# A change to a kernel

A Trainium2 kernel in Tile. Each change is traced through the code before it is run; then its result is given, and at the end why.

## The inputs

From the reference program:

~~~python
D_MODEL = 1024
BATCH = 1
SEQ = 1024
DEPTH = 1
HEAD_DIM = 64
N_ATTN_HEADS = 8
N_GMLP_GROUPS = 8
D_ATTN = N_ATTN_HEADS * HEAD_DIM
D_GMLP = N_GMLP_GROUPS * HEAD_DIM
D_MIX = D_ATTN + D_GMLP
D_IN = 3 * D_ATTN + 2 * D_GMLP
DILATIONS = ((128, 1), (512, 4), (2048, 16))
ROPE_THETA = 500000.0
ROPE_DIM = HEAD_DIM // 4
CHUNK = 128
D_FF = 2816
CONV_WIDTH = 3
D_PLE = 256
LN_EPS = 1e-5
ALPHA = (2.0 * DEPTH) ** 0.25
BETA = (8.0 * DEPTH) ** -0.25
NEG_INF = -1e30
kernel_name = "hybrid_dilated_attn_gmlp_deepnorm_layer"
_first_inputs = setup_inputs
_narrow_inputs = setup_inputs
~~~

The reference program's inputs, by name, type and shape:

~~~text
x: float32 [1, 1024, 1024]
p: float32 [1, 1, 1024, 256]
positions: int32 [1, 1024]
w_in: float32 [1, 1024, 2560]
ln_z_g: float32 [1, 512]
ln_z_b: float32 [1, 512]
w_s: float32 [1, 8, 128, 128]
b_s: float32 [1, 8, 128]
w_o: float32 [1, 1024, 1024]
ln1_g: float32 [1, 1024]
ln1_b: float32 [1, 1024]
w_ff_a: float32 [1, 1024, 2816]
w_ff_b: float32 [1, 1024, 2816]
conv_w: float32 [1, 3, 2816]
conv_b: float32 [1, 2816]
w_ff_down: float32 [1, 2816, 1024]
ln2_g: float32 [1, 1024]
ln2_b: float32 [1, 1024]
w_ple_gate: float32 [1, 1024, 1024]
b_ple_gate: float32 [1, 1024]
w_ple_in: float32 [1, 256, 1024]
ln3_g: float32 [1, 1024]
ln3_b: float32 [1, 1024]
~~~

## The kernel

This version passes the check below. Parts that the changes do not touch are left out, as marked.

~~~python
import collections
import math
from contextlib import ExitStack
import concourse.bass as bass
import concourse.tile as tile
from concourse import mybir
from concourse._compat import with_exitstack
import concourse._compat as _compat
def _warn_once_fixed(msg, *args, **kwargs):
    kwargs.pop("level", None)
    pass
_compat.warn_once_per_call_stack = _warn_once_fixed
_compat.log.warn_once_per_call_stack = _warn_once_fixed
try:
    import concourse.bass as _b
    _b.log.warn_once_per_call_stack = _warn_once_fixed
except Exception:
    pass
F32 = mybir.dt.float32
F32R = mybir.dt.float32r
I32 = mybir.dt.int32
AF = mybir.ActivationFunctionType
OP = mybir.AluOpType
PSUM = bass.MemoryType.PSUM
DRAM = bass.MemoryType.DRAM
S = 1024
DM = 1024
NT = S // 128
KB = DM // 128
H = 8
DH = 64
DFF = 2816
NF = DFF // 128
NG = NF // 2
DPLE = 256
ALPHA = 2.0 ** 0.25
EPS = 1e-5
NEG = -1e30
INV_FREQ = [1.0, 0.1939227432012558, 0.03760603070259094, 0.007292664609849453,
            0.0014142135623842478, 0.00027424818836152554, 5.3182957344688475e-05,
            1.0313385246263351e-05]
MAGIC = 12582912.0
TWO_PI = (6.28125, 0.0019350051879882812, 3.0199159819567e-07)
PI_CLAMP = 3.1415925
@with_exitstack
def hybrid_layer(ctx, tc, x, xT, pT, pos, w_in, ln_z_g, ln_z_b, w_sT, b_sT, w_o,
# ... lines 47 to 49 left out
    PE, ACT, DVE, POOL, SP = nc.tensor, nc.scalar, nc.vector, nc.gpsimd, nc.sync
    ctx.enter_context(tc.manual_schedule())
    consts = ctx.enter_context(tc.tile_pool(name="consts", bufs=1))
    pool = ctx.enter_context(tc.tile_pool(name="pool", bufs=1))
    small = ctx.enter_context(tc.tile_pool(name="small", bufs=2))
    dram = ctx.enter_context(tc.tile_pool(name="dram", bufs=1, space=DRAM))
    def big(shape, dt, name):
        return pool.tile(shape, dt, name=name, tag="L", bufs=3)
    def page(shape, dt, name):
        return pool.tile(shape, dt, name=name, tag="pg", bufs=24)
    def wpage(shape, dt, name):
        return pool.tile(shape, dt, name=name, tag="w", bufs=12)
    def rawpage(shape):
        return pool.tile(shape, F32, name="raw", tag="raw", bufs=2)
    psR = ctx.enter_context(tc.tile_pool(name="psR", bufs=1, space=PSUM, side="right"))
    psL, n_t, n_d = [], [0], [0]
    def psum_left(name):
        close_psum()
        cm = tc.tile_pool(name=name, bufs=2, space=PSUM)
        psL.extend([cm.__enter__(), cm])
    def close_psum():
        if psL:
            psL[1].__exit__(None, None, None)
            psL.clear()
    def ps1(tag):
        if tag == "T":
            tag = ("D1", "B", "B")[n_t[0] % 3]
            n_t[0] += 1
        if tag == "P":
            return psL[0].tile([128, 512], F32, name=tag, tag=tag, bufs=4)
        if tag in ("S", "O"):
            return psL[0].tile([128, 512], F32, name=tag, tag=tag, bufs=2)
        return psR.tile([128, 512], F32, name=tag, tag=tag, bufs=2 if tag == "B" else 1)
    def psA(name):
        return psL[0].tile([128, 1024], F32, name=name, tag="A", bufs=2)
    def psB(name):
        return ps1("B")
    def psD(name):
        n_d[0] += 1
        return ps1(f"D{(n_d[0] + 1) % 2}")
    def copy(eng, dst, src):
        if eng is ACT:
            ACT.activation(dst, src, AF.Copy)
        else:
            eng.tensor_copy(dst, src)
    def split(hi, lo, src, hi_eng=ACT, lo_eng=DVE):
        copy(hi_eng, hi, src)
        lo_eng.tensor_tensor(lo, src, hi.bitcast(F32), OP.subtract)
    def load_w(src, shape, name, hi_eng=ACT, lo_eng=POOL, parts=1, alloc=wpage):
        raw = rawpage(shape)
        hi = alloc(shape, F32R, name + "h")
        lo = alloc(shape, F32R, name + "l")
        n = shape[1] // parts
        for q in range(parts):
            SP.dma_start(raw[:, q * n:(q + 1) * n], src[:, q * n:(q + 1) * n])
        for q in range(parts):
            sl = slice(q * n, (q + 1) * n)
            split(hi[:, sl], lo[:, sl], raw[:, sl], hi_eng, lo_eng)
        return hi, lo
    def mm3(ps, sh, sl, mh, ml, first, last):
        PE.matmul(ps, sh, mh, start=first, stop=False)
        PE.matmul(ps, sh, ml, start=False, stop=False)
        PE.matmul(ps, sl, mh, start=False, stop=last)
    def bcast(dst, vec, n, eng=SP):
        eng.dma_start(dst, bass.AP(tensor=vec.tensor, offset=vec.offset, ap=[[0, 128], [1, n]]))
        return dst
    ctx.callback(close_psum)
    psum_left("psA1")
    ident = consts.tile([128, 128], F32, name="ident")
    mask = consts.tile([128, S], F32, name="mask")
    posi = consts.tile([128, NT], I32, name="posi")
    inv = consts.tile([128, 8], F32, name="inv")
    bs = consts.tile([128, H], F32, name="bs")
    cw = consts.tile([128, NF, 4], F32, name="cw")
    warm = wpage([128, 512], mybir.dt.bfloat16, "warm")
    DVE.memset(warm, 0.0)
    neghalf = consts.tile([128, 1], F32, name="neghalf")
    POOL.memset(neghalf, -0.5)
    negone = consts.tile([128, 2], F32, name="negone")
    POOL.memset(negone, -1.0)
    cos_t = consts.tile([128, NT, 8], F32, name="cos_t")
    sin_t = consts.tile([128, NT, 8], F32, name="sin_t")
    def ln_stats(src, n, eps=EPS):
        nch = n // 512
        st = small.tile([128, 2, 6], F32, name="st", bufs=2)
        for c in range(nch):
            DVE.bn_stats(st[:, c, :], src[:, c * 512:(c + 1) * 512])
        return ln_rs(st[:, 0:nch, :], eps)
    def ln_rs(st, eps):
        mv = small.tile([128, 2], F32, name="mv", bufs=3)
        DVE.bn_aggr(mv, st)
        rs = small.tile([128, 1], F32, name="rs", bufs=3)
        POOL.tensor_scalar(rs, mv[:, 1:2], eps, None, op0=OP.add)
        POOL.tensor_tensor(rs, rs, neghalf, OP.pow)
        return mv, rs
    def ln_dve(dst, src, mv, rs, g_bc, b_bc):
        DVE.scalar_tensor_tensor(dst, src, mv[:, 0:1], g_bc, op0=OP.subtract, op1=OP.mult)
        DVE.scalar_tensor_tensor(dst, dst, rs[:, 0:1], b_bc, op0=OP.mult, op1=OP.add)
    def ln_act_pool(dst, src, mv, rs, g_bc, b_bc):
        nb = small.tile([128, 1], F32, name="nb", bufs=2)
        DVE.scalar_tensor_tensor(nb, mv[:, 0:1], -1.0, rs, op0=OP.mult, op1=OP.mult)
        ACT.activation(dst, src, AF.Identity, bias=nb[:, 0:1], scale=rs[:, 0:1])
        POOL.tensor_tensor(dst, dst, g_bc, OP.mult)
        POOL.tensor_tensor(dst, dst, b_bc, OP.add)
    x1acc_d = dram.tile([NT, 128, DM], F32, name="x1acc_d")
    x1_d = dram.tile([NT, 128, DM], F32, name="x1_d")
    hid_d = dram.tile([NG, 128, 7, 512], F32, name="hid_d")
    xh = [[None] * 4 for _ in range(2)]
    xl = [[None] * 4 for _ in range(2)]
    def load_x(kh, tp, parts=1):
        raw = page([128, 4, 256], F32, "xraw")
        xh[kh][tp] = page([128, 4, 256], F32R, "xh")
        xl[kh][tp] = page([128, 4, 256], F32R, "xl")
        st = 4 // parts
        for k in range(0, 4, st):
            SP.dma_start(raw[:, k:k + st, :], xT[kh, tp, :, k:k + st, :])
        for k in range(0, 4, st):
            split(xh[kh][tp][:, k:k + st, :], xl[kh][tp][:, k:k + st, :], raw[:, k:k + st, :])
    def xs(a, k, i):
        return a[k // 4][i // 2][:, k % 4, (i % 2) * 128:(i % 2 + 1) * 128]
    class Loader:
        def __init__(self, srcs, shape, name, lo_eng=POOL):
            self.srcs, self.shape, self.name, self.lo_eng = srcs, shape, name, lo_eng
            self.done = []
        def load(self, n=1):
            for _ in range(n):
                self.done.append(load_w(self.srcs[len(self.done)], self.shape, self.name, lo_eng=self.lo_eng))
        def __getitem__(self, k):
            return self.done[k]
    def group(g, lo_eng=DVE):
        return Loader([w_in[g, s] for s in range(4)], [128, 2, 512], "wi", lo_eng)
    W = []
# ... lines 182 to 216 left out
    W = Wu
# ... lines 218 to 220 left out
    def z_norm(i, zz, stats):
        ln_dve(zz, zz, *stats, gbz[:, 0, :], gbz[:, 1, :])
        split(znh[:, i, :], znl[:, i, :], zz)
# ... lines 224 to 236 left out
    def dense_pair(j, W, pa):
        for k in range(KB):
            mh = W[k // 2][0][:, k % 2, :]
            ml = W[k // 2][1][:, k % 2, :]
            for t in range(2):
                i = 2 * j + t
                mm3(pa[:, t * 512:(t + 1) * 512], xs(xh, k, i), xs(xl, k, i), mh, ml, k == 0, k == KB - 1)
            yield
    def run(gen):
        for _ in gen:
            pass
    u = big([128, NT, 512], F32, "u")
    def gmlp(ch):
        for g in range(H):
            ps = (psB if g % 2 else psD)("gps")[:, 0:256]
            psv = ps.rearrange("p (c d) -> p c d", c=4)
            cs, gs = slice(4 * ch, 4 * ch + 4), slice(g * 64, (g + 1) * 64)
            mm3(psv, wsh[:, g, :], wsl[:, g, :], znh[:, cs, gs], znl[:, cs, gs], True, True)
            uv = u[:, cs, gs]
            DVE.scalar_tensor_tensor(uv, psv, bs[:, g:g + 1], uv, op0=OP.add, op1=OP.mult)
            yield
    gms = {}
    def gm_T(i):
        gt = psB("gt")
        for k in range(4):
            PE.transpose(gt[:, k * 128:(k + 1) * 128], u[:, i, k * 128:(k + 1) * 128], ident)
        gm = page([128, 2, 512], F32R, "gm")
        split(gm[:, 0, :], gm[:, 1, :], gt)
        gms[i] = gm
    def wo_mm(ps, a, hf, WO):
        cs = slice(hf * 512, (hf + 1) * 512)
        for k in range(4):
            mm3(ps, a(0, k), a(1, k), WO[k][0][:, cs], WO[k][1][:, cs], k == 0, k == 3)
    WOL = Loader([w_o[4 + k] for k in range(4)], [128, 1024], "wol", DVE)
# ... lines 271 to 303 left out
    def wo_low(i):
        gm = gms.pop(i)
        xr = page([128, DM], F32, "xr")
        ACT.dma_start(xr, x[i * 128:(i + 1) * 128, :])
        for hf in range(2):
            ps = psD("wops")
            wo_mm(ps, lambda hl, k: gm[:, hl, k * 128:(k + 1) * 128], hf, WOL)
            xsl = xr[:, hf * 512:(hf + 1) * 512]
            DVE.scalar_tensor_tensor(xsl, xsl, ALPHA, ps, op0=OP.mult, op1=OP.add)
        if i > 0:
            ACT.dma_start(x1acc_d[i - 1], xrs.pop(i - 1))
        xrs[i] = xr
# ... lines 316 to 330 left out
    for sc in (1024.0, 1.0):
        DVE.tensor_scalar(nn, ang, 1.0 / (2.0 * math.pi * sc), MAGIC, op0=OP.mult, op1=OP.add)
        DVE.tensor_scalar(nn, nn, -MAGIC, None, op0=OP.add)
        for cc in TWO_PI:
            DVE.scalar_tensor_tensor(ang, nn, -cc * sc, ang, op0=OP.mult, op1=OP.add)
    DVE.tensor_scalar(ang, ang, PI_CLAMP, -PI_CLAMP, op0=OP.min, op1=OP.max)
    ACT.activation(sin_t, ang, AF.Sin)
    DVE.tensor_scalar(nn, ang, -1.0, None, op0=OP.mult)
    DVE.tensor_tensor(nn, nn, ang, OP.max)
    DVE.tensor_scalar(nn, nn, -1.0, math.pi / 2, op0=OP.mult, op1=OP.add)
    ACT.activation(cos_t, nn, AF.Sin)
    KE = big([128, 4, S], F32R, "KE")
    KO = big([128, 4, S], F32R, "KO")
    VL = big([128, 4, H, 128], F32R, "VL")
    VP = {}
    def vs(kb):
        if kb < 4:
            return VL[:, kb]
        if kb not in VP:
            VP[kb] = page([128, H, 128], F32R, "VP")
        return VP[kb]
    W = Wv
    Wk = group(1)
    for j in range(4):
# ... lines 355 to 360 left out
        for t in range(2):
            v = vs(2 * j + t)
            split(v[:, :, 0:64], v[:, :, 64:128], pa[:, t * 512:(t + 1) * 512].rearrange("p (h d) -> p h d", h=H))
    def rope(tok, j):
        tv = tok.rearrange("p a (h d) -> p a h d", h=H)
        cb = cos_t[:, 2 * j:2 * j + 2, None, :].to_broadcast([128, 2, H, 8])
        sb = sin_t[:, 2 * j:2 * j + 2, None, :].to_broadcast([128, 2, H, 8])
        r = page([128, 4, 2, H, 8], F32, "rt")
        x1 = tv[:, :, :, 0:8]
        x2 = tv[:, :, :, 8:16]
        POOL.tensor_tensor(r[:, 0], x1, cb, OP.mult)
        POOL.tensor_tensor(r[:, 1], x2, sb, OP.mult)
        POOL.tensor_tensor(r[:, 2], x2, cb, OP.mult)
        POOL.tensor_tensor(r[:, 3], x1, sb, OP.mult)
        POOL.tensor_tensor(x1, r[:, 0], r[:, 1], OP.subtract)
        POOL.tensor_tensor(x2, r[:, 2], r[:, 3], OP.add)
    def tok_T(tok, t, tag="B"):
        kt = ps1(tag)
        for k in range(4):
            PE.transpose(kt[:, k * 128:(k + 1) * 128], tok[:, t, k * 128:(k + 1) * 128], ident)
        return kt.rearrange("p (a b) -> p a b", a=4)
    def k_post(j, tok, t):
        kt = tok_T(tok, t)
        ts = slice((2 * j + t) * 128, (2 * j + t + 1) * 128)
        copy(ACT, KE[0:64, :, ts], kt[0:64])
        copy(ACT, KO[64:128, :, ts], kt[64:128])
        DVE.tensor_tensor(KE[64:128, :, ts], kt[0:64], KE[0:64, :, ts].bitcast(F32), OP.subtract)
        DVE.tensor_tensor(KO[0:64, :, ts], kt[64:128], KO[64:128, :, ts].bitcast(F32), OP.subtract)
    QE, QO, QL = {}, {}, {}
    def q_post(j, t):
# ... lines 391 to 401 left out
        def rest():
            copy(DVE, qe[64:128, :, ts], kt[0:64])
            DVE.tensor_tensor(ql[0:64, :, ts], kt[0:64], qe[0:64, :, ts].bitcast(F32), OP.subtract)
            DVE.tensor_tensor(ql[64:128, :, ts], kt[64:128], qo[64:128, :, ts].bitcast(F32), OP.subtract)
        return rest
    W = Wk
    Wq = group(0)
    post = None
    for j in range(4):
        pa = psA("kps")
        g = dense_pair(j, W, pa)
        if post is not None:
            for t in range(2):
                for _ in range(5 - 3 * t):
# ... lines 416 to 426 left out
    W = Wq
    q_toks = {}
    def q_dense(j):
        tok = page([128, 2, 512], F32, "tok")
        for t in range(2):
            ps = ps1("O") if j == 1 and t == 1 else ps1("D0")
            i = 2 * j + t
            for k in range(KB):
                mm3(ps, xs(xh, k, i), xs(xl, k, i), W[k // 2][0][:, k % 2, :], W[k // 2][1][:, k % 2, :],
                    k == 0, k == KB - 1)
                if k % 2 == 1 and k < KB - 1:
                    yield
            ACT.activation(tok[:, t, :], ps, AF.Copy, scale=0.125)
# ... lines 440 to 453 left out
    WOU = []
    def load_wou():
        for k in range(4):
            raw = rawpage([128, DM])
            hi = wpage([128, DM], F32R, "wouh")
            lo = wpage([128, DM], F32R, "woul")
            WOU.append((hi, lo))
            SP.dma_start(raw, w_o[k])
            if k:
                yield
            for hf in range(2):
                cs = slice(hf * 512, (hf + 1) * 512)
                copy(ACT, hi[:, cs], raw[:, cs])
                yield
                POOL.tensor_tensor(lo[:, cs], raw[:, cs], hi[:, cs].bitcast(F32), OP.subtract)
            if k == 0:
                yield
    unit_state = {}
    mixes = {}
    def unit_PV(I, h, m, pt):
        st = unit_state[I, h]
        if m == 0:
            st["o"] = ps1("O")
        o = st["o"]
        for kb in (2 * m, 2 * m + 1):
            full = kb <= 2 * I
            src = (kb - 2 * m) * 256
            osl = o[:, 0:256] if full else o[:, 128:256]
            wd = 256 if full else 128
            v = vs(kb)[:, h, :]
            for hl in range(2):
                PE.matmul(osl, v, pt[:, hl, src:src + wd], start=kb == 0 and hl == 0,
                          stop=kb == 2 * I + 1 and hl == 1)
    def unit_out(I, h):
        st = unit_state.pop((I, h))
        o = st["o"]
        p, odd = divmod(h, 2)
        if h == 0:
            mixes[I] = wpage([128, 4, 256], F32, "mixf")
        r, r2 = (slice(64, 128), slice(0, 64)) if odd else (slice(0, 64), slice(64, 128))
        ot = small.tile([128, 256], F32, name="ot", bufs=1)
        copy(ACT, ot[r], o[r2, 0:256])
        mix = mixes[I][r, p, :]
        later.append(lambda: DVE.tensor_tensor(mix, o[r, 0:256], ot[r], OP.add))
    x1 = {}
    lnp = []
    def ln1_gen(i, quick):
        xr = x1[i]
        st = small.tile([128, 2, 6], F32, name="st", bufs=2)
        for c in range(2):
            DVE.bn_stats(st[:, c, :], xr[:, c * 512:(c + 1) * 512])
            if not quick:
                yield
        mv = small.tile([128, 2], F32, name="mv", bufs=3)
        DVE.bn_aggr(mv, st)
        rs = small.tile([128, 1], F32, name="rs", bufs=3)
        POOL.tensor_scalar(rs, mv[:, 1:2], EPS, None, op0=OP.add)
        POOL.tensor_tensor(rs, rs, neghalf, OP.pow)
        if quick:
            ln_dve(xr, xr, mv, rs, *lnp)
            SP.dma_start(x1_d[i], xr)
            return
        yield
        nb = small.tile([128, 1], F32, name="nb", bufs=2)
# ... lines 518 to 523 left out
        for par, op in ((lnp[0], OP.mult), (lnp[1], OP.add)):
            for hf in range(2):
# ... lines 526 to 528 left out
                yield
        SP.dma_start(x1_d[i], xr)
    sides = []
    def advance():
        for g in list(sides):
            if next(g, "end") == "end":
                sides.remove(g)
    mix_hl = {}
    def mix_pages():
        return wpage([128, 4, 256], F32R, "mixh"), wpage([128, 4, 256], F32R, "mixl")
    def early_mix(I):
        mh, ml = mix_hl[I] = mix_pages()
        mf = mixes[I]
        copy(ACT, mh[:, 0:3], mf[:, 0:3])
        later.append(lambda: DVE.tensor_tensor(ml[:, 0:3], mf[:, 0:3], mh[:, 0:3].bitcast(F32), OP.subtract))
    def wo_up(I):
        if not lnp:
            lnp.append(bcast(page([128, DM], F32, "g1"), ln1_g, DM))
            lnp.append(bcast(page([128, DM], F32, "b1"), ln1_b, DM))
        mf = mixes.pop(I)
        mh, ml = mix_hl.pop(I, None) or mix_pages()
        for t in range(2):
            xr = x1[2 * I + t] = page([128, DM], F32, "x1")
            SP.dma_start(xr, x1acc_d[2 * I + t])
        for ps in ((slice(3, 4),) if I == 3 else (slice(0, 2), slice(2, 4))):
            copy(ACT, mh[:, ps], mf[:, ps])
            yield "stop"
            DVE.tensor_tensor(ml[:, ps], mf[:, ps], mh[:, ps].bitcast(F32), OP.subtract)
        if I < 3:
            yield "stop"
        for t in range(2):
            xr = x1[2 * I + t]
            ts = slice(t * 128, (t + 1) * 128)
            for hf in range(2):
                cs = slice(hf * 512, (hf + 1) * 512)
                ps = ps1("D1" if I == 3 and hf else "D0")
                for k in range(4):
                    mm3(ps, mh[:, k, ts], ml[:, k, ts], WOU[k][0][:, cs], WOU[k][1][:, cs], k == 0, k == 3)
# ... lines 567 to 571 left out
    def s_chunks(I):
        out = []
        for part in range(2):
            n = (2 * I + part + 1) * 128
            out += [(part, c0, min(512, n - c0), c0 + 512 >= n) for c0 in range(0, n, 512)]
        return out
    def unit_S(I, h, chunk):
        part, c0, w_, last = chunk
        st = unit_state.setdefault((I, h), {})
        n = (2 * I + part + 1) * 128
        p, odd = divmod(h, 2)
        ts = slice(part * 128, (part + 1) * 128)
        q_hi = (QO if odd else QE)[I][:, p, ts]
        K = KO if odd else KE
        r = slice(64, 128) if odd else slice(0, 64)
        q_lo = QL[I][r, p, ts]
        if part == 0 and c0 == 0:
            st["den"] = small.tile([128, 2], F32, name="den", bufs=5)
            st["nmx"] = small.tile([128, 4], F32, name="nmx", bufs=5)
            st["sp"] = page([128, S], F32, "sp")
            st[0] = st["sp"][:, 0:n]
        elif part == 1 and c0 == 0:
            if I < 2:
                st[1] = st["sp"][:, n - 128:2 * n - 128]
            else:
                st["sp2"] = page([128, S], F32, "sp2")
                st[1] = st["sp2"][:, 0:n]
        if I == 0 and part == 1:
            o = st["ps"][:, 128:128 + w_]
        else:
# ... lines 602 to 612 left out
        def ttr():
            DVE.tensor_tensor_reduce(dst, o, mask[:, m0:m0 + w_], op0=OP.add, op1=OP.min,
                                     accum_out=acc, scale=-1.0, scalar=prev)
        return ttr
    def unit_exp(I, h, part):
        st = unit_state[I, h]
        ACT.activation(st[part], st[part], AF.Exp, bias=st["m", part], scale=-1.0,
                       accum_out=st["den"][:, part:part + 1])
    def unit_norm(I, h):
        st = unit_state[I, h]
        rd = small.tile([128, 2], F32, name="rd", bufs=4)
        POOL.tensor_tensor(rd, st["den"], negone, OP.pow)
        for part in range(2):
            POOL.tensor_scalar(st[part], st[part], rd[:, part:part + 1], 1.0, op0=OP.mult, op1=OP.mult)
    def unit_T(I, h, m):
        st = unit_state[I, h]
        pp = ps1("T")
        blocks = [(0, 2 * m), (1, 2 * m)] + ([(0, 2 * m + 1)] if m < I else []) + [(1, 2 * m + 1)]
        for n, (part, kb) in enumerate(blocks):
            PE.transpose(pp[:, n * 128:(n + 1) * 128], st[part][:, kb * 128:(kb + 1) * 128], ident)
        w_ = len(blocks) * 128
        pt = page([128, 2, 512], F32R, "pt")
        copy(ACT, pt[:, 0, 0:w_], pp[:, 0:w_])
        later.append(lambda: DVE.tensor_tensor(pt[:, 1, 0:w_], pp[:, 0:w_], pt[:, 0, 0:w_].bitcast(F32),
                                               OP.subtract))
        return pt
    units = [(I, h) for I in range(4) for h in range(H)]
    pages_of = [1 if I < 2 else 2 for I, h in units]
# ... lines 641 to 643 left out
    def pump(k):
        for _ in range(k):
            while queue:
                r = next(queue[0], "end")
                if r != "end":
                    break
                queue.pop(0)
            if queue and r == "stop":
                return
    def attention(plan):
        slot = 0
# ... lines 655 to 657 left out
        def flush(keep):
            while len(pending) > keep:
                a = pending.pop(0)
                unit_PV(*a)
                if a[2] == a[0]:
                    outs.append(a[:2])
        for n in range(-3, len(units)):
            if n in plan:
                plan[n]()
            news = []
            v = s_ptr
            if v < len(units) and v - n <= 3 and sum(pages_of[max(n, 0):v + 1]) <= 6:
                news = [(v, ch) for ch in s_chunks(units[v][0])]
                s_ptr += 1
            banks = units[n][0] + 1 if n >= 0 else 1
            for m in range(banks):
                take = -(-len(news) // (banks - m))
                ttrs = [unit_S(*units[v], ch) for v, ch in news[:take]]
                for f in ttrs + later:
# ... lines 677 to 681 left out
                for v, ch in news[:take]:
                    if ch[3]:
                        due.append((slot + 1, "e", lambda v=v, p=ch[0]: unit_exp(*units[v], p)))
                        if ch[0] == 1:
                            due.append((slot + 2, "n", lambda v=v: unit_norm(*units[v])))
                news = news[take:]
                if n >= 0:
                    I, h = units[n]
                    pt = unit_T(I, h, m)
                    pending.append((I, h, m, pt))
                    flush(3)
                if posts and slot >= posts[0][0] and posts[0][1] in q_toks:
                    later.append(q_post(*posts.pop(0)[1:]))
                pump(rate[0])
                for o in outs:
# ... lines 697 to 710 left out
    class XOp:
        def __init__(self, alloc):
            self.hl = alloc()
        def dst(self, hl, j):
            cs = slice(j * 128, (j + 1) * 128)
            if len(self.hl) == 1:
                return [(self.hl[0][:, hl, :, cs], slice(0, 4))]
            return [(self.hl[2 * hl + c][:, :, cs], slice(2 * c, 2 * c + 2)) for c in range(2)]
        def mov(self, hl, k):
            if len(self.hl) == 1:
                return self.hl[0][:, hl, k, :]
            return self.hl[2 * hl + k // 2][:, k % 2, :]
    def op_big():
        return [big([128, 2, 4, 512], F32R, "xop")]
    def op_pages(alloc):
        return lambda: [alloc([128, 2, 512], F32R, "xop") for _ in range(4)]
    op_alloc = {"B11": op_big, "B21": op_big, "T2": op_big, "B22": op_pages(wpage),
                "T3": op_pages(page), "T1": op_pages(page), "T4": op_pages(page)}
    xops, tc12, tc34 = {}, {}, {}
    def t_pair(eng, j):
        e, o = x1[2 * j], x1[2 * j + 1]
        t = tc12[j] = page([128, DM], F32, "tc12")
        eng.tensor_tensor(t[:, 0:512], o[:, 0:512], e[:, 0:512], OP.subtract)
        eng.tensor_tensor(t[:, 512:1024], o[:, 512:1024], t[:, 0:512], OP.subtract)
    def t_pair2(eng, j):
        e, o = x1[2 * j], x1[2 * j + 1]
        t = tc34[j] = page([128, DM], F32, "tc34")
        eng.tensor_tensor(t[:, 0:512], o[:, 512:1024], o[:, 0:512], OP.subtract)
        eng.tensor_tensor(t[:, 512:1024], e[:, 512:1024], tc12[j][:, 512:1024], OP.subtract)
    def op_src(op, j):
        if op == "B11":
            return x1[2 * j][:, 0:512]
        if op == "B21":
            return x1[2 * j][:, 512:1024]
        if op == "B22":
            return x1[2 * j + 1][:, 512:1024]
        t = tc12 if op in ("T1", "T2") else tc34
        return t[j][:, 0:512] if op in ("T1", "T3") else t[j][:, 512:1024]
    def op_T(op, j, tag="B", defer=False):
        if op not in xops:
            xops[op] = XOp(op_alloc[op])
        ps = ps1(tag)
        src = op_src(op, j)
        for k in range(4):
            PE.transpose(ps[:, k * 128:(k + 1) * 128], src[:, k * 128:(k + 1) * 128], ident)
        pv = ps.rearrange("p (a b) -> p a b", a=4)
        his, los = xops[op].dst(0, j), xops[op].dst(1, j)
        for hi, sl in his:
            copy(ACT, hi, pv[:, sl])
        def sub():
            for (hi, sl), (lo, _) in zip(his, los):
                DVE.tensor_tensor(lo, pv[:, sl], hi.bitcast(F32), OP.subtract)
        if defer:
            later.append(sub)
        else:
            sub()
    def xt_gen():
        for j in range(2):
            for op in ("B11", "B21"):
                op_T(op, j, tag="S", defer=True)
                yield "stop"
# ... lines 772 to 787 left out
    def at_12():
        pump(20)
        sides.append(wou)
    def at_17():
        while next(wou, "end") != "end":
            pass
        rate[0] = 2
        queue.append(wo_up(0))
    def at_20():
        queue.append(wo_up(1))
    def at_25():
        rate[0] = 1
        queue.append(wo_up(2))
    attention({12: at_12, 17: at_17, 20: at_20, 25: at_25,
               30: lambda: queue.append(xt_gen()), 31: lambda: early_mix(3)})
    pump(100)
    raws = {}
    def load_raw(w, g, e):
        src = w_a if w == 0 else w_b
        r = rawpage([128, DM]) if e == 0 else wpage([128, DM], F32, "wraw")
        SP.dma_start(r, src[2 * g + e])
        raws[w, e] = r
    SEQ = ("A11", "A12", "S2", "S3", "A22", "S1", "S4")
    XOPS = ("B11", "B21", "T2", "T3", "T4", "T1", "B22")
    wops, s24 = {}, {}
    LO, HI = slice(0, 512), slice(512, 1024)
    def prep(q, alloc=None):
        if q >= NG * 14:
            return
        g, r = divmod(q, 14)
        p, w = divmod(r, 2)
        op = SEQ[p]
        alloc = alloc or wpage
        r0, r1 = raws[w, 0], raws.get((w, 1))
        if op == "S2":
            t = s24[w] = page([128, DM], F32, "s24")
            DVE.tensor_tensor(r0[:, LO], r0[:, LO], r1[:, LO], OP.subtract)
            DVE.tensor_tensor(t[:, LO], r1[:, HI], r0[:, LO], OP.subtract)
            DVE.tensor_tensor(t[:, HI], r0[:, HI], t[:, LO], OP.subtract)
            DVE.tensor_tensor(r1[:, LO], r1[:, LO], r1[:, HI], OP.add)
        src = {"A11": (r0, LO), "A12": (r0, HI), "S2": (s24.get(w), LO), "S3": (r0, LO), "A22": (r1, HI),
               "S1": (r1, LO), "S4": (s24.get(w), HI)}[op]
        t = alloc([128, 2, 4, 128], F32R, "wop")
        split(t[:, 0].rearrange("p a b -> p (a b)"), t[:, 1].rearrange("p a b -> p (a b)"), src[0][:, src[1]],
              ACT, POOL)
        wops[q] = t
        if op == "S3" and g + 1 < NG:
            load_raw(w, g + 1, 0)
        if op == "S1" and g + 1 < NG:
            load_raw(w, g + 1, 1)
    banks, ctile, tt = {}, {}, {}
    def eo(t, e):
        return t.rearrange("p (j e c) -> p e j c", e=2, c=128)[:, e]
    def blk(t):
        return t.rearrange("p (j c) -> p j c", c=128)
    def product(q):
        g, r = divmod(q, 14)
        p, w = divmod(r, 2)
        tag = ("P", "P") if p % 2 == 0 else (("D0", "D1") if g == 0 or p == 3 else ("B", "B"))
        bank = banks[p, w] = ps1(tag[w])
        t, x = wops.pop(q), xops[XOPS[p]]
        for k in range(4):
            mm3(bank, t[:, 0, k, :], t[:, 1, k, :], x.mov(0, k), x.mov(1, k), k == 0, k == 3)
    def evac(q):
        g, r = divmod(q, 14)
        p, w = divmod(r, 2)
        if p == 1:
            return
        if p == 0:
            ctile[g, w, 0] = page([128, S], F32, "ct")
        if p == 3:
            ctile[g, w, 1] = page([128, S], F32, "ct")
        c0, c1 = ctile[g, w, 0], ctile.get((g, w, 1))
        bank = blk(banks.pop((p, w)))
        if p == 0:
            copy(ACT, eo(c0, 0), bank)
        if p == 2:
            DVE.tensor_tensor(eo(c0, 1), eo(c0, 0), bank, OP.add)
            DVE.tensor_tensor(eo(c0, 0), eo(c0, 0), blk(banks.pop((1, w))), OP.add)
        if p == 3:
            DVE.tensor_tensor(eo(c1, 1), eo(c0, 1), bank, OP.add)
        if p == 4:
            DVE.tensor_tensor(eo(c1, 0), eo(c1, 1), bank, OP.add)
        if p == 5:
            DVE.tensor_tensor(eo(c1, 1), eo(c1, 1), bank, OP.add)
            DVE.tensor_tensor(eo(c0, 1), eo(c0, 1), bank, OP.add)
        if p == 6:
            DVE.tensor_tensor(eo(c0, 1), eo(c0, 1), bank, OP.add)
    def conv1(g, e):
        f = 2 * g + e
        c = ctile.pop((g, 0, e))
        t = tt[g, e] = page([128, S], F32, "ht")
        ACT.activation(t, c, AF.Identity, bias=cw[:, f, 3:4], scale=cw[:, f, 2:3])
        DVE.scalar_tensor_tensor(t[:, 1:S], c[:, 0:S - 1], cw[:, f, 1:2], t[:, 1:S], op0=OP.mult, op1=OP.add)
        DVE.scalar_tensor_tensor(t[:, 2:S], c[:, 0:S - 2], cw[:, f, 0:1], t[:, 2:S], op0=OP.mult, op1=OP.add)
    def conv2(g, e):
        ACT.activation(tt[g, e], tt[g, e], AF.Gelu)
    def conv3(g, e):
        POOL.tensor_tensor(tt[g, e], tt[g, e], ctile[g, 1, e], OP.mult)
    def hid_out(g):
        t0, t1 = tt.pop((g, 0)), tt.pop((g, 1))
        c0, c1 = ctile.pop((g, 1, 0)), ctile.pop((g, 1, 1))
        DVE.tensor_tensor(blk(c0[:, LO]), eo(t0, 0), eo(t0, 1), OP.subtract)
        DVE.tensor_tensor(blk(c0[:, HI]), eo(t1, 1), blk(c0[:, LO]), OP.subtract)
        DVE.tensor_tensor(blk(c1[:, LO]), eo(t1, 0), blk(c0[:, HI]), OP.subtract)
        DVE.tensor_tensor(blk(c1[:, HI]), eo(t0, 1), eo(t1, 1), OP.add)
        hv = hid_d[g].rearrange("p o (j c) -> p o j c", c=128)
        SP.dma_start(hv[:, 0], eo(t0, 0))
        SP.dma_start(hv[:, 1], eo(t1, 0))
        SP.dma_start(hv[:, 2], eo(t1, 1))
        SP.dma_start(hid_d[g][:, 3:5, :], c0.rearrange("p (a b) -> p a b", a=2))
        SP.dma_start(hid_d[g][:, 5:7, :], c1.rearrange("p (a b) -> p a b", a=2))
    HIDX = {"A11": 0, "A12": 1, "A22": 2, "S3": 3, "S2": 4, "S4": 5, "S1": 6}
    n = 0
    for r in wo_up(3):
        n += 1
        if n == 2:
            for w in range(2):
                load_raw(w, 0, 0)
        if n in (3, 7, 11):
            t_pair(POOL, n // 4)
        if n in (8, 10):
            op_T("B11" if n == 8 else "B21", 2)
        if 12 <= n < 16:
            prep(n - 12, page)
        advance()
    op_T("B11", 3)
    op_T("B21", 3)
    while sides:
        advance()
    psum_left("psP")
    for w in range(2):
        load_raw(w, 0, 1)
    t_pair(DVE, 3)
    first = {3: [("T2", j) for j in range(4)], 4: [("B22", j) for j in range(4)], 5: [("T3", j) for j in range(4)],
             7: [("T4", j) for j in range(4)], 9: [("T1", j) for j in range(4)]}
    todo = collections.defaultdict(list)
    LOOK = 5
    for q in range(NG * 14):
        if q in first:
            for a in first[q]:
                op_T(*a)
            if q == 3:
                for j in range(4):
                    t_pair2(POOL, j)
        product(q)
        if q > 0:
            evac(q - 1)
        for f, *a in todo.pop(q, ()):
            f(*a)
        if q + LOOK >= 4:
            if q == 0:
                prep(4)
            prep(q + LOOK)
        if q % 14 == 0:
            g = q // 14
            for d, f, e in ((12, conv1, 1), (13, conv2, 1), (14, conv3, 1), (14, conv1, 0), (15, conv2, 0),
                            (16, conv3, 0), (18, hid_out, None)):
                todo[q + d].append((f, g) if e is None else (f, g, e))
    evac(NG * 14 - 1)
    for q in sorted(todo):
        for f, *a in todo[q]:
            f(*a)
    DSEQ = ("A11", "A12", "S2", "S4", "S3", "S1", "A22")
    wd0 = []
    for q in range(3):
        wd0.append(big([128, 4, DM], F32, "wd0"))
        n = min(4, NG - 4 * q)
        SP.dma_start(wd0[q][:, 0:n, :], w_down.rearrange("(g e) p n -> e p g n", e=2)[0, :, 4 * q:4 * q + n, :])
    wd1 = []
    for g in range(NG):
        wd1.append(page([128, DM], F32, "wd1"))
        SP.dma_start(wd1[g], w_down[2 * g + 1])
    for i in range(NT):
        x1[i] = page([128, DM], F32, "x1r")
        SP.dma_start(x1[i], x1_d[i])
    aops, bops, araw = {}, {}, {}
    def prep_down(n):
        if n >= 7 * NG:
            return
        p, g = divmod(n, NG)
        if g % 2 == 0:
            m = min(2, NG - g)
            araw[n] = rawpage([128, 2, 512])
            SP.dma_start(araw[n][:, 0:m, :],
                         hid_d[g:g + m].rearrange("g p o n -> p g o n")[:, :, HIDX[DSEQ[p]], :])
            if m == 2:
                araw[n + 1] = araw[n]
        ra = araw.pop(n)[:, g % 2, :]
        A = aops[n] = wpage([128, 2, 512], F32R, "aop")
        split(A[:, 0], A[:, 1], ra, ACT, POOL)
        w0, w1 = wd0[g // 4][:, g % 4, :], wd1[g]
        b11, b12, b21, b22 = w0[:, LO], w0[:, HI], w1[:, LO], w1[:, HI]
        if p == 2:
            DVE.tensor_tensor(b11, b12, b11, OP.subtract)
            src = wpage([128, 512], F32, "t2")
            DVE.tensor_tensor(src, b22, b11, OP.subtract)
            DVE.tensor_tensor(b21, b21, src, OP.subtract)
        elif p == 4:
            DVE.tensor_tensor(b12, b22, b12, OP.subtract)
            src = b12
        else:
            src = (b11, b21, None, b22, None, b11, b21)[p]
        B = bops[n] = wpage([128, 2, 512], F32R, "bop")
        split(B[:, 0], B[:, 1], src)
    DEST = [[(0, 0), (0, 1), (1, 1), (1, 0)], [(0, 0)], [(0, 1), (1, 1), (1, 0)], [(0, 1)], [(1, 1), (1, 0)],
            [(0, 1), (1, 1)], [(1, 0)]]
    touched = set()
    evq = []
    def evac_down(e, hf, j, bank):
        d = x1[2 * j + e][:, HI if hf else LO]
        if (e, hf, j) in touched:
            DVE.tensor_tensor(d, d, bank, OP.add)
        else:
            touched.add((e, hf, j))
            DVE.scalar_tensor_tensor(d, d, ALPHA, bank, op0=OP.mult, op1=OP.add)
    def drain(k):
        for _ in range(min(k, len(evq))):
            evac_down(*evq.pop(0))
    def down_product(p, hook=None):
        tags = ("B", "B", "D0", "D1") if p in (1, 3, 5) else ("P",) * 4
        bank = [ps1(t) for t in tags]
        for g in range(NG):
            n = p * NG + g
            A, B = aops.pop(n), bops.pop(n)
            for j in range(4):
                cs = slice(j * 128, (j + 1) * 128)
                mm3(bank[j], A[:, 0, cs], A[:, 1, cs], B[:, 0], B[:, 1], g == 0, g == NG - 1)
            prep_down(n + 2)
            drain(2)
            if hook:
                hook(g)
        evq.extend((e, hf, j, bank[j]) for e, hf in DEST[p] for j in range(4))
    prep_down(0)
    prep_down(1)
    for p in range(6):
        down_product(p)
    wgh = [big([128, 4, DM], F32R, "wgh0"), big([128, 4, DM], F32R, "wgh1")]
    wgl0 = big([128, 4, DM], F32R, "wgl0")
    wg = []
    def load_gate(k):
        raw = wpage([128, DM], F32, "graw")
        SP.dma_start(raw, w_gate[k])
        hi = wgh[k // 4][:, k % 4, :]
        lo = wgl0[:, k, :] if k < 4 else wpage([128, DM], F32R, "wgl")
        split(hi, lo, raw, ACT, DVE if k % 2 else POOL)
        wg.append((hi, lo))
    plw, plp = [], []
    g2 = bcast(page([128, DM], F32, "g2"), ln2_g, DM, SP)
    b2 = bcast(page([128, DM], F32, "b2"), ln2_b, DM, SP)
    x2T = {}
    def x2_T(i, split_banks=False):
        x2h = page([128, KB, 128], F32R, "x2h")
        x2l = page([128, KB, 128], F32R, "x2l")
        if split_banks:
            pts = [ps1("B"), ps1("B")]
        else:
            pt = psA("x2p")
            pts = [pt[:, 0:512], pt[:, 512:1024]]
        for k in range(KB):
            PE.transpose(pts[k // 4][:, (k % 4) * 128:(k % 4 + 1) * 128], x1[i][:, k * 128:(k + 1) * 128], ident)
        if split_banks:
            for c in range(2):
                split(x2h[:, 4 * c:4 * c + 4, :], x2l[:, 4 * c:4 * c + 4, :],
                      pts[c].rearrange("p (a b) -> p a b", a=4))
        else:
            split(x2h, x2l, pt.rearrange("p (a b) -> p a b", a=KB))
        x2T[i] = (x2h, x2l)
    def gate(i, nxt, mid):
        x2h, x2l = x2T.pop(i)
        ts = slice(i * 128, (i + 1) * 128)
        last = nxt is None
        th = page([128, DM], F32, "th")
        pieces = [slice(0, 512), slice(512, 768), slice(768, 1024)] if last else [slice(0, 512), slice(512, 1024)]
        st = small.tile([128, 3, 6], F32, name="st3", bufs=1)
        for n, cs in enumerate(pieces):
            w_ = cs.stop - cs.start
            pp = psB("pp")[:, 0:w_]
            for k in range(2):
                mm3(pp, plp[k][0][:, ts], plp[k][1][:, ts], plw[k][0][:, cs], plw[k][1][:, cs], k == 0, k == 1)
            ps = psD("gps2")[:, 0:w_]
            for k in range(KB):
                mm3(ps, x2h[:, k, :], x2l[:, k, :], wg[k][0][:, cs], wg[k][1][:, cs], k == 0, k == KB - 1)
            t = th[:, cs]
            DVE.tensor_tensor(t, ps, bg[:, cs], OP.add)
            ACT.activation(t, t, AF.Tanh, scale=0.5)
            DVE.scalar_tensor_tensor(t, t, 1.0, pp, op0=OP.add, op1=OP.mult)
            DVE.scalar_tensor_tensor(t, x1[i][:, cs], 2.0 * ALPHA, t, op0=OP.mult, op1=OP.add)
            if n == 0:
                if not last:
                    x2_T(nxt)
                if mid:
                    mid()
            DVE.bn_stats(st[:, n, :], t)
        mv, rs = ln_rs(st[:, 0:len(pieces), :], 4.0 * EPS)
        if not last:
            ln_act_pool(th, th, mv, rs, g3, b3)
            SP.dma_start(out[i * 128:(i + 1) * 128, :], th)
            return
        a, b, c = pieces
        for cs in (c, a, b):
            DVE.scalar_tensor_tensor(th[:, cs], th[:, cs], mv[:, 0:1], g3[:, cs], op0=OP.subtract, op1=OP.mult)
        POOL.tensor_scalar(th[:, c], th[:, c], rs[:, 0:1], 1.0, op0=OP.mult, op1=OP.mult)
        POOL.tensor_tensor(th[:, c], th[:, c], b3[:, c], OP.add)
        for cs in (a, b):
            DVE.scalar_tensor_tensor(th[:, cs], th[:, cs], rs[:, 0:1], b3[:, cs], op0=OP.mult, op1=OP.add)
            SP.dma_start(out[i * 128:(i + 1) * 128, cs], th[:, cs])
        ACT.dma_start(out[i * 128:(i + 1) * 128, c], th[:, c])
    def ln2(i):
        mv, rs = ln_stats(x1[i], DM)
        return lambda: ln_dve(x1[i], x1[i], mv, rs, g2, b2)
    order = [0, 2, 4, 6, 1, 3, 5, 7]
    rests = []
    def hook(g):
        nonlocal bg, g3, b3
        if 1 <= g < 9:
            load_gate(g - 1)
        if g in (1, 4):
            rests.append(ln2(order[g // 3]))
        if g in (2, 5):
            rests.pop()()
        if g == 6:
            bg = bcast(page([128, DM], F32, "bg"), b_gate, DM)
            plw.append(load_w(w_ple[0], [128, 1024], "wp", alloc=page))
        if g == 7:
            x2_T(0, True)
        if g == 8:
            plw.append(load_w(w_ple[1], [128, 1024], "wp", alloc=page))
        if g == 9:
            for k in range(2):
                plp.append(load_w(pT[k], [128, S], "pt", alloc=page))
    bg = g3 = b3 = None
    down_product(6, hook)
    drain(99)
    psum_left("psA3")
    g3 = bcast(rawpage([128, DM]), ln3_g, DM)
    b3 = bcast(rawpage([128, DM]), ln3_b, DM)
    for n, i in enumerate(order):
        nxt = order[n + 1] if n + 1 < NT else None
        gate(i, nxt, ln2(order[n + 2]) if n + 2 < NT else None)
def kernel(**inputs):
    import numpy as np
    import concourse.bacc as bacc
    from concourse.bass_utils import run_bass_kernel_spmd
    a = {k: np.asarray(v) for k, v in inputs.items()}
    lay = {}
    x = a["x"][0]
    lay["x"] = x
    lay["xT"] = x.T.reshape(2, 4, 128, 4, 256).transpose(0, 3, 2, 1, 4)
    lay["pT"] = a["p"][0, 0].T.reshape(2, 128, S)
    lay["pos"] = a["positions"][0].reshape(NT, 128).T
    lay["w_in"] = a["w_in"][0].reshape(4, 2, 128, 5, 512).transpose(3, 0, 2, 1, 4)
    lay["ln_z_g"] = a["ln_z_g"][0]
    lay["ln_z_b"] = a["ln_z_b"][0]
    lay["w_sT"] = a["w_s"][0].transpose(2, 0, 1)
    lay["b_sT"] = a["b_s"][0].T
    lay["w_o"] = a["w_o"][0].reshape(8, 128, DM)
    lay["ln1_g"] = a["ln1_g"][0]
    lay["ln1_b"] = a["ln1_b"][0]
    lay["w_a"] = a["w_ff_a"][0].reshape(KB, 128, NF, 128).transpose(2, 1, 0, 3)
    lay["w_b"] = a["w_ff_b"][0].reshape(KB, 128, NF, 128).transpose(2, 1, 0, 3)
    cw = np.concatenate([a["conv_w"][0], a["conv_b"]], axis=0)
    lay["conv"] = cw.reshape(4, NF, 128).transpose(2, 1, 0)
    lay["w_down"] = a["w_ff_down"][0].reshape(NF, 128, DM)
    lay["ln2_g"] = a["ln2_g"][0]
    lay["ln2_b"] = a["ln2_b"][0]
    lay["w_gate"] = a["w_ple_gate"][0].reshape(KB, 128, DM)
    lay["b_gate"] = a["b_ple_gate"][0]
    lay["w_ple"] = a["w_ple_in"][0].reshape(2, 128, DM)
    lay["ln3_g"] = a["ln3_g"][0]
    lay["ln3_b"] = a["ln3_b"][0]
    col = np.arange(S)
    delta = (7 - col // 128)[None, :] * 128 + np.arange(128)[:, None] - (col % 128)[None, :]
    cnt = ((delta >= 0) & (delta <= 128)).astype(np.int64)
    cnt = cnt + ((delta >= 0) & (delta <= 512) & (delta % 4 == 0))
    cnt = cnt + ((delta >= 0) & (delta <= 2048) & (delta % 16 == 0))
# ... lines 1164 to 1169 left out
    for name, v in lay.items():
        v = np.ascontiguousarray(v)
        arrays[f"in_{name}_dram"] = v
        args[name] = nc.dram_tensor(f"in_{name}_dram", v.shape, mybir.dt.from_np(v.dtype),
                                    kind="ExternalInput").ap()
    args["out"] = nc.dram_tensor("out_0_dram", (S, DM), F32, kind="ExternalOutput").ap()
# ... lines 1176 to 1180 left out
~~~

## The check

Each version is built for the chip and then run in the instruction-level simulator with its race detector on. The run must end, and the outputs must be finite and agree with the reference within bounds. A version can fail by a data race, a semaphore race, a deadlock, NaN or inf, wrong values, a read of memory that it has not written, or a refusal by the build. The simulator fills memory that was never written with NaN and refuses most reads of bytes that still belong to an earlier tile. Tile gives a tile its slot at its first write; tiles of one tag take their slots in the order in which the code first writes them, while other ready work may be reordered; a deadlock over slots is found when the kernel is built. The race detector takes semaphore waits and drains, with what follows from them, as order. Queue order serves between TensorE's matmuls and transposes, except in the row-tile case below; on another engine it does not order a compute instruction's write after an earlier compute instruction's read, whatever the distance. It also counts as data races, when nothing orders them, two engines on one PSUM bank and 32-partition quadrant, reads included; two matmuls from different row tiles of one tiling mode into one bank and quadrant; and two Pool instructions in which different Q7 cores both read or both write the same 16 partitions, the cores being counted from each operand's start partition. A wait on an engine's compute instruction covers its earlier compute instructions. Most reads of SBUF or PSUM bytes last written under another tensor's name are refused, padding included.

## Change 1, to the kernel above

~~~diff
--- before.py
+++ after.py
@@ -919,6 +919,61 @@
     for w in range(2):
         load_raw(w, 0, 1)
     t_pair(DVE, 3)
+    DSEQ = ("A11", "A12", "S2", "S4", "S3", "S1", "A22")
+    wd0, wd1 = [], []
+    aops, bops, araw = {}, {}, {}
+    def load_wd0(q):
+        wd0.append(big([128, 4, DM], F32, "wd0"))
+        for g in range(4 * q, min(4 * q + 4, NG)):
+            SP.dma_start(wd0[q][:, g % 4, :], w_down[2 * g])
+    def load_wd1(n):
+        for g in range(len(wd1), min(len(wd1) + n, NG)):
+            wd1.append(page([128, DM], F32, "wd1"))
+            SP.dma_start(wd1[g], w_down[2 * g + 1])
+    def load_x1(n):
+        for i in range(len(x1r), min(len(x1r) + n, NT)):
+            x1r.append(i)
+            x1[i] = page([128, DM], F32, "x1r")
+            SP.dma_start(x1[i], x1_d[i])
+    x1r = []
+    starts = [(p, g) for p in range(7) for g in range(0, NG, 2)]
+    def fetch():
+        if not starts:
+            return
+        p, g = starts.pop(0)
+        m = min(2, NG - g)
+        r = rawpage([128, 2, 512])
+        SP.dma_start(r[:, 0:m, :], hid_d[g:g + m].rearrange("g p o n -> p g o n")[:, :, HIDX[DSEQ[p]], :])
+        for c in range(m):
+            araw[p * NG + g + c] = r
+    def prep_down(n):
+        if n >= 7 * NG:
+            return
+        p, g = divmod(n, NG)
+        ra = araw.pop(n)[:, g % 2, :]
+        A = aops[n] = wpage([128, 2, 512], F32R, "aop")
+        split(A[:, 0], A[:, 1], ra, ACT, POOL)
+        if g % 2 or g == NG - 1:
+            fetch()
+        w0 = wd0[g // 4][:, g % 4, :]
+        b11, b12 = w0[:, LO], w0[:, HI]
+        if p:
+            b21, b22 = wd1[g][:, LO], wd1[g][:, HI]
+        if p == 2:
+            DVE.tensor_tensor(b11, b12, b11, OP.subtract)
+            src = wpage([128, 512], F32, "t2")
+            DVE.tensor_tensor(src, b22, b11, OP.subtract)
+            DVE.tensor_tensor(b21, b21, src, OP.subtract)
+        elif p == 4:
+            DVE.tensor_tensor(b12, b22, b12, OP.subtract)
+            src = b12
+        else:
+            src = b11 if p in (0, 5) else b22 if p == 3 else b21
+        B = bops[n] = wpage([128, 2, 512], F32R, "bop")
+        split(B[:, 0], B[:, 1], src)
+    swap = {2: lambda: load_wd0(0), 4: lambda: load_wd0(1), 6: lambda: load_wd0(2), 8: lambda: load_wd1(4),
+            9: fetch, 10: lambda: (load_wd1(4), fetch()), 11: lambda: prep_down(0),
+            12: lambda: load_wd1(3), 13: lambda: prep_down(1)}
     first = {3: [("T2", j) for j in range(4)], 4: [("B22", j) for j in range(4)], 5: [("T3", j) for j in range(4)],
              7: [("T4", j) for j in range(4)], 9: [("T1", j) for j in range(4)]}
     todo = collections.defaultdict(list)
@@ -930,6 +985,8 @@
             if q == 3:
                 for j in range(4):
                     t_pair2(POOL, j)
+        if q >= 14 * (NG - 1) and q % 14 in swap:
+            swap[q % 14]()
         product(q)
         if q > 0:
             evac(q - 1)
@@ -944,52 +1001,6 @@
             for d, f, e in ((12, conv1, 1), (13, conv2, 1), (14, conv3, 1), (14, conv1, 0), (15, conv2, 0),
                             (16, conv3, 0), (18, hid_out, None)):
                 todo[q + d].append((f, g) if e is None else (f, g, e))
-    evac(NG * 14 - 1)
-    for q in sorted(todo):
-        for f, *a in todo[q]:
-            f(*a)
-    DSEQ = ("A11", "A12", "S2", "S4", "S3", "S1", "A22")
-    wd0 = []
-    for q in range(3):
-        wd0.append(big([128, 4, DM], F32, "wd0"))
-        n = min(4, NG - 4 * q)
-        SP.dma_start(wd0[q][:, 0:n, :], w_down.rearrange("(g e) p n -> e p g n", e=2)[0, :, 4 * q:4 * q + n, :])
-    wd1 = []
-    for g in range(NG):
-        wd1.append(page([128, DM], F32, "wd1"))
-        SP.dma_start(wd1[g], w_down[2 * g + 1])
-    for i in range(NT):
-        x1[i] = page([128, DM], F32, "x1r")
-        SP.dma_start(x1[i], x1_d[i])
-    aops, bops, araw = {}, {}, {}
-    def prep_down(n):
-        if n >= 7 * NG:
-            return
-        p, g = divmod(n, NG)
-        if g % 2 == 0:
-            m = min(2, NG - g)
-            araw[n] = rawpage([128, 2, 512])
-            SP.dma_start(araw[n][:, 0:m, :],
-                         hid_d[g:g + m].rearrange("g p o n -> p g o n")[:, :, HIDX[DSEQ[p]], :])
-            if m == 2:
-                araw[n + 1] = araw[n]
-        ra = araw.pop(n)[:, g % 2, :]
-        A = aops[n] = wpage([128, 2, 512], F32R, "aop")
-        split(A[:, 0], A[:, 1], ra, ACT, POOL)
-        w0, w1 = wd0[g // 4][:, g % 4, :], wd1[g]
-        b11, b12, b21, b22 = w0[:, LO], w0[:, HI], w1[:, LO], w1[:, HI]
-        if p == 2:
-            DVE.tensor_tensor(b11, b12, b11, OP.subtract)
-            src = wpage([128, 512], F32, "t2")
-            DVE.tensor_tensor(src, b22, b11, OP.subtract)
-            DVE.tensor_tensor(b21, b21, src, OP.subtract)
-        elif p == 4:
-            DVE.tensor_tensor(b12, b22, b12, OP.subtract)
-            src = b12
-        else:
-            src = (b11, b21, None, b22, None, b11, b21)[p]
-        B = bops[n] = wpage([128, 2, 512], F32R, "bop")
-        split(B[:, 0], B[:, 1], src)
     DEST = [[(0, 0), (0, 1), (1, 1), (1, 0)], [(0, 0)], [(0, 1), (1, 1), (1, 0)], [(0, 1)], [(1, 1), (1, 0)],
             [(0, 1), (1, 1)], [(1, 0)]]
     touched = set()
@@ -1013,13 +1024,17 @@
             for j in range(4):
                 cs = slice(j * 128, (j + 1) * 128)
                 mm3(bank[j], A[:, 0, cs], A[:, 1, cs], B[:, 0], B[:, 1], g == 0, g == NG - 1)
+            if n == 0:
+                evac(14 * NG - 1)
+            for f, *a in todo.pop(14 * NG + n, ()):
+                f(*a)
             prep_down(n + 2)
+            if p == 0 and g > 4:
+                load_x1(2)
             drain(2)
             if hook:
                 hook(g)
         evq.extend((e, hf, j, bank[j]) for e, hf in DEST[p] for j in range(4))
-    prep_down(0)
-    prep_down(1)
     for p in range(6):
         down_product(p)
     wgh = [big([128, 4, DM], F32R, "wgh0"), big([128, 4, DM], F32R, "wgh1")]
@@ -1108,14 +1123,14 @@
             rests.pop()()
         if g == 6:
             bg = bcast(page([128, DM], F32, "bg"), b_gate, DM)
+        if g == 7:
             plw.append(load_w(w_ple[0], [128, 1024], "wp", alloc=page))
         if g == 7:
             x2_T(0, True)
         if g == 8:
             plw.append(load_w(w_ple[1], [128, 1024], "wp", alloc=page))
-        if g == 9:
-            for k in range(2):
-                plp.append(load_w(pT[k], [128, S], "pt", alloc=page))
+        if g in (9, 10):
+            plp.append(load_w(pT[g - 9], [128, S], "pt", alloc=page))
     bg = g3 = b3 = None
     down_product(6, hook)
     drain(99)
~~~

### Trace

1. The diff, in order.
   - Block before the FFN loop: `DSEQ`, `wd0`, `wd1`, `aops`, `bops`, `araw` move up. New `load_wd0` (tag L), `load_wd1` and `load_x1` (tag pg), `fetch` (tag raw), `prep_down` (tag w), and the `swap` table.
   - Loop: `swap[q % 14]()` runs before `product(q)` for q = 140 to 153.
   - The tail `evac(153)`, the leftover `todo` flush and the old bulk loads go.
   - `down_product`: `evac` at n = 0, `todo.pop(154 + n)`, `load_x1(2)` for p = 0 and g = 5 onwards. The early `prep_down(0)` and `prep_down(1)` calls go.
   - `hook`: the `w_ple[0]` load moves from g = 6 to g = 7, and the two `pT` loads split over g = 9 and 10.

2. Tag L has 3 slots, held by B11, B21 and T2. With `XOPS`, B11 is read by products 140 and 141, B21 by 142 and 143, T2 by 144 and 145. `load_wd0(0)`, `(1)` and `(2)` come at 142, 144 and 146, each after its predecessor's last reader in code order. The per-row loads `w_down[2 * g]` name the same rows as the old `e=0` view. `wd0[2]` gets rows 8 to 10 in columns 0 to 2; `g % 4` for g = 8 to 10 reads only those. Closed.

3. Can pages (24) run out at q = 148? T3 was last read by product 147. Live: T4 and T1 (8), `ct` (10,0,0), (10,1,0), (10,0,1) (3), and `s24[1]`, read by prep(153) in trip 148 (1). Group 9's `ht` and `ct` ended with `hid_out(9)` at 126 + 18 = 144. That is 12; four `wd1` make 16, and `ct` (10,1,1) makes 17. At 150 T4 and `s24` are gone: 4 + 4 + 4 + 4 = 16. At 152: 4 `ct` + 11 `wd1` + 1 `ht` = 16. In p = 0, n = 0 the second `ht` comes and (10,0,0) ends: 11 + 2 + 2 = 15. After `hid_out(10)`, eight `x1r` give 19. The limit is not reached.

4. Tag w (12). At 151 before the product: B22 4, wops 151 to 153 give 3, `aop` and `bop` of n = 0 give 2: nine. The `wraw` tiles ended with the S1 preps of 150 and 151, in trips 145 and 146. At 153: 4 + 1 + 4 = 9. In p = 2, with `prep_down(n + 2)` after product n, there are two live pairs at n + 1 and n + 2, one of them being made, plus one `t2`. Fits.

5. Tag raw (2). Group 10's `r0` tiles were last read by the S3 preps of 146 and 147, in trips 141 and 142, and `g + 1 < NG` stops reloading. Fetch 1, pair (0,0), is at 149 and fetch 2, (0,2), at 150. `prep_down(0)` at 151 and `prep_down(1)` at 153 read pair (0,0); the latter then calls `fetch()`, after the `split` that last reads that slot. So fetch 3, (0,4), reuses it legally. The odd pair: (0,10) has m = 1, its `prep_down(10)` reads index 0, and `g == NG - 1` fetches again. Each fetch follows the end of one pair, so two pairs are live at most.

6. Is `hid_d[10]` read before it is written? `hid_out(10)` sits in `todo[158]`, popped at n = 4. Fetch 4 comes with `prep_down(3)` (g = 1), fetch 5 with `prep_down(5)` (g = 3) and reads rows 8 and 9, fetch 6, pair (0,10), with `prep_down(7)` at g = 5. All five `SP.dma_start` writes are traced at n = 4, so the read is a tracked dependence on a DRAM tile. The Trainium skill's DMA page says queue placement orders nothing and only the completion semaphore does; Tile places that wait. Written first.

7. Leftover `todo`: entries 154 (conv3 e = 1, conv1 e = 0), 155, 156 and 158 match n = 0, 1, 2 and 4. `evac(153)` is traced before conv3 of (10,0) at n = 2, so the `eo(c0, 1)` it updates is complete. No entry is lost; trips 152 and 153 pop their own inside the loop.

8. PSUM tag P has 4 slots. `down_product(0)` takes `("P",) * 4`, yet product 153 (p = 6, w = 1) also holds a P bank, and `evac(14 * NG - 1)` now stands after the n = 0 matmuls. Five tiles want four slots. Deadlock? Bank (6,0) ended in `evac(152)` at trip 153, and the p = 4 banks earlier, so banks 0 to 2 find slots. The first matmul of `bank[3]` must wait for `evac(153)`, a VectorE add. That add needs only product 153 on TensorE and `ctile[10,1,0]`, both earlier. What precedes it on VectorE is `evac(152)` and the `prep_down(1)` subtraction, neither needing a matmul after product 153. TensorE waits on VectorE and nothing waits back. In the build, the add is ready work on another engine that may be placed before the blocked write. No cycle.

9. Later P and B/D banks: p = 0 queues 16 entries, `drain(2)` over 11 trips of p = 1 empties them before p = 2 takes P again. In p = 0 `evq` is empty, so no `x1` is touched. `load_x1(2)` at g = 5, 6, 7 and 8 covers all 8 tiles before p = 1's first drain.

10. `prep_down` values: `src` gives b11 for p = 0 and 5, b22 for 3, b21 for 1 and 6, matching the removed tuple. `wd1` is not touched at p = 0, and all 11 are loaded by 152. In-place edits of `b11`, `b21` and `b12` keep their order. Operands and engines are the former kinds.

11. Hook raw slots in p = 6: the last fetch (6,10) comes at g = 5. At g = 6 both slots are live, (6,8) and (6,10). At g = 7 `prep_down` of g = 9 frees the first, so `w_ple[0]` fits; at g = 8 the second frees; g = 9 and 10 follow. Pages at g = 7: `x1r` 8, `g2`, `b2`, `bg` 3, `wd1` 1, `wp` 2, `x2` 2. Fine.

12. Weighing: every slot, value and DRAM read closes. The riskiest access is the `bank[3]` write in step 8, closed by `evac(14 * NG - 1)` depending only on product 153. The forecast is a pass, with the remainder on a slot deadlock at build.

Verdict before the run: it passes the check (chance of passing: 82 in 100).

### Result

The version passed the check.

## Why change 1 passed

A near version deadlocked:

~~~text
DeadlockException: Deadlock detected!
Tile raw_9297 (needed by I-9300, InstDMACopy from kernel.py::104) is waiting for a slot of tag 'raw' (without tag= or offset=, a tile's tag is its name) of pool 'pool' (bufs=2); all of that tag's slots are held by raw_9204, raw_9260.
If the tiles on a line above must be live at the same time, raise bufs= for their tag or give some of them another tag.
  line 1191, in kernel: with tile.TileContext(nc) as tc:
~~~

From that version to this one:

~~~diff
--- before.py
+++ after.py
@@ -1124,4 +1124,5 @@
         if g == 6:
             bg = bcast(page([128, DM], F32, "bg"), b_gate, DM)
+        if g == 7:
             plw.append(load_w(w_ple[0], [128, 1024], "wp", alloc=page))
         if g == 7:
@@ -1129,7 +1130,6 @@
         if g == 8:
             plw.append(load_w(w_ple[1], [128, 1024], "wp", alloc=page))
-        if g == 9:
-            for k in range(2):
-                plp.append(load_w(pT[k], [128, S], "pt", alloc=page))
+        if g in (9, 10):
+            plp.append(load_w(pT[g - 9], [128, S], "pt", alloc=page))
     bg = g3 = b3 = None
     down_product(6, hook)
~~~

The place most likely to break is tag `raw` (`bufs=2`) in pass p = 6. `fetch` now loads ahead. The 42nd and last start, (6,10), is fetched when `prep_down(73)` ends pair (6,6), inside trip g = 5. From then both slots hold (6,8) and (6,10). Trip g = 6 runs `prep_down(74)`, which reads only half of (6,8); the other half is read by `prep_down(75)` in trip g = 7.

The kept line is `if g == 7:` before the `w_ple[0]` load. The hook runs after `prep_down(n + 2)`, so (6,8) is finished there. At g = 8 `prep_down(76)` has finished (6,10).

The near version loaded `w_ple[0]` under `g == 6`. Its message has a `raw` tile needed by a DMA while two others hold all slots; line 104 is the `SP.dma_start` in `load_w`, and by the count above `w_ple[0]` is the only `load_w` load that meets two slots with readers still to come, so `raw_9297` is that load's tile and `raw_9204` and `raw_9260` are (6,8) and (6,10). Its splits stand before those of `prep_down(75)` in the same engines' code order, so the release waits behind the load. The kernel before the change was safe because `prep_down` took a `raw` tile only at `g % 2 == 0`, leaving one slot free at g = 6.

The rule, from the message and code: a slot frees only after its tile's last use, here its last reader. Spreading the `pT` loads looks immaterial: not run alone.

On a chip. No chip run of this version is shown, and a pass in the simulator leaves that open.

The trace in hindsight. Step 11 decided the case: "At g = 6 both slots are live, (6,8) and (6,10)", then "At g = 7 `prep_down` of g = 9 frees the first". The recount of 42 starts, with the last fetched at g = 5, agrees. Step 12 named the `bank[3]` write of step 8 as riskiest; step 8's doubt whether the build places `evac(14 * NG - 1)` before the blocked write was a guess about the builder, and the pass settles it for the build. The page count of step 3 (17 at most while `wd1` loads, 19 after `load_x1`) recounts the same.

To carry over. When loads into a small tag are moved ahead of their use, recount which tiles of that tag still have a later reader at every other place that takes a slot from it, here the `hook` loads through `rawpage`.
